# A change to a kernel

A Trainium2 kernel in Tile. Each change is traced through the code before it is run; then its result is given, and at the end why.

## The inputs

From the reference program:

~~~python
D_MODEL = 1024
BATCH = 1
SEQ = 256
DEPTH = 2
MEM_LEN = 256
CONV_WIDTH = 256
CONV_K = 3
RET_HEADS = 4
RET_QK_DIM = 64
RET_V_DIM = 128
RET_CHUNK = 128
RET_QK = RET_HEADS * RET_QK_DIM
RET_V = RET_HEADS * RET_V_DIM
ROPE_BASE = 10000.0
SG_GROUPS = 4
SG_GROUP_DIM = 64
SG_WIDTH = SG_GROUPS * SG_GROUP_DIM
SG_CHUNK = 128
N_BRANCH = 3
XA_HEADS = 4
XA_HEAD_DIM = D_MODEL // XA_HEADS
D_FF = -(-8 * D_MODEL // (3 * 256)) * 256
EPS = 1e-6
IN_WIDTHS = (CONV_WIDTH, CONV_WIDTH, CONV_WIDTH,
             RET_QK, RET_QK, RET_V, RET_V,
             2 * SG_WIDTH,
             N_BRANCH * D_MODEL)
IN_COLS = int(sum(IN_WIDTHS))
IN_SPLITS = [int(s) for s in np.cumsum(IN_WIDTHS)[:-1]]
kernel_name = "hybrid_conv_retention_sgu_xattn_block"
_drawn_inputs = setup_inputs
def setup_inputs(seed: int = 0) -> dict:
    key = jax.random.key(seed)
    ks = jax.random.split(key, 32)
    L = DEPTH
    f32 = jnp.float32
    def w(k, shape, fan_in):
        return jax.random.normal(k, shape, f32) * (fan_in ** -0.5)
    def gain(k, shape):
        return 1.0 + 0.02 * jax.random.normal(k, shape, f32)
    return {
        "x": jax.random.normal(ks[0], (BATCH, SEQ, D_MODEL), f32),
        "mem": jax.random.normal(ks[1], (BATCH, MEM_LEN, D_MODEL), f32),
        "norm_mix": gain(ks[2], (L, D_MODEL)),
        "w_in": w(ks[3], (L, D_MODEL, IN_COLS), D_MODEL),
        "conv_w": 0.5 * jax.random.normal(ks[4], (L, CONV_K, CONV_WIDTH), f32),
        "w_a_out": w(ks[5], (L, CONV_WIDTH, D_MODEL), CONV_WIDTH),
        "ret_gn": gain(ks[6], (L, RET_V)),
        "w_b_out": w(ks[7], (L, RET_V, D_MODEL), RET_V),
        "sg_ln": gain(ks[8], (L, SG_WIDTH)),
        "sg_w": w(ks[9], (L, SG_GROUPS, SG_CHUNK, SG_CHUNK), SG_CHUNK),
        "sg_b": 1.0 + 0.1 * jax.random.normal(ks[10], (L, SG_GROUPS, SG_CHUNK), f32),
        "w_c_out": w(ks[11], (L, SG_WIDTH, D_MODEL), SG_WIDTH),
        "w_o": w(ks[12], (L, D_MODEL, D_MODEL), D_MODEL),
        "norm_xa": gain(ks[13], (L, D_MODEL)),
        "norm_mem": gain(ks[14], (L, D_MODEL)),
        "xa_q": w(ks[15], (L, D_MODEL, D_MODEL), D_MODEL),
        "xa_k": w(ks[16], (L, D_MODEL, D_MODEL), D_MODEL),
        "xa_v": w(ks[17], (L, D_MODEL, D_MODEL), D_MODEL),
        "xa_o": w(ks[18], (L, D_MODEL, D_MODEL), D_MODEL),
        "norm_ffn": gain(ks[19], (L, D_MODEL)),
        "w1": w(ks[20], (L, D_MODEL, D_FF), D_MODEL),
        "w3": w(ks[21], (L, D_MODEL, D_FF), D_MODEL),
        "w2": w(ks[22], (L, D_FF, D_MODEL), D_FF),
        "final_norm": gain(ks[23], (D_MODEL,)),
    }
def setup_inputs(seed=0):
    import zlib
    import numpy as np
    out = dict(_drawn_inputs(seed))
    spreads = {}
    factors = {'ret_gn': 6.311,
     'sg_ln': 8.0,
     'norm_xa': 8.0,
     'norm_mem': 8.0,
     'norm_ffn': 3.065,
     'final_norm': 2.906}
    for name, (base, spread) in spreads.items():
        noise = np.random.default_rng([zlib.crc32(name.encode()), seed]).standard_normal(out[name].shape)
        drawn = base * np.exp(spread * noise) if base else spread * noise
        out[name] = __import__('jax').numpy.asarray(drawn.astype(out[name].dtype))
    for name, factor in factors.items():
        out[name] = (out[name] * factor).astype(out[name].dtype)
    return out
~~~

## The kernel

This version passes the check below. Lines that stand in the diff are not repeated here, as marked.

~~~python
import math
from contextlib import ExitStack
import numpy as np
import concourse.bass as bass
import concourse.tile as tile
from concourse import mybir
from concourse.masks import make_identity
from concourse._compat import with_exitstack
F32 = mybir.dt.float32
F32R = mybir.dt.float32r
AF = mybir.ActivationFunctionType
ALU = mybir.AluOpType
AX = mybir.AxisListType
P = 128
D = 1024
S = 256
L = 2
KT = D // P
# ... lines 19 to 28 stand in the diff
    nc = tc.nc
    V, A, G, T = nc.vector, nc.scalar, nc.gpsimd, nc.tensor
    const = ctx.enter_context(tc.tile_pool(name="const", bufs=1))
# ... lines 32 to 38 stand in the diff
    def f32(t):
        return t.bitcast(F32)
# ... lines 41 to 88 stand in the diff
        else:
# ... lines 90 to 213 stand in the diff
            r = slice(64 * (h % 2), 64 * (h % 2) + 64)
            hp = h // 2
            T.matmul(ps[:, 0:256], qkT[r, 1, hp, 0:P], qkT[r, 0, hp, :], start=True, stop=True)
# ... lines 217 to 238 stand in the diff
        su = mb[:, 10].rearrange("p (b d) -> p b d", b=2)
# ... lines 240 to 253 stand in the diff
        rs8 = wrk.tile([P, 8], F32, tag="rs8", name="rs8")
        os_ = []
        for b in range(2):
            ps = pss.tile([P, 512], F32, tag="sm", name=f"o{l}_{b}")
            os_.append(ps)
            for h in range(4):
                hs = slice(h * P, (h + 1) * P)
                T.matmul(ps[:, hs], scT[:, h, b * P:(b + 1) * P], vs[:, 0, hs], start=True, stop=(b == 0))
                if b:
                    T.matmul(ps[:, hs], scT[:, h, 256:384], vs[:, 1, hs], start=False, stop=True)
            for h in range(4):
                V.bn_stats(st8[:, 4 * b + h], ps[:, h * P:(h + 1) * P])
                V.bn_aggr(mv8[:, 4 * b + h], st8[:, 4 * b + h])
        A.activation(rs8, mv8[:, :, 1], AF.Sqrt, bias=eps)
        V.reciprocal(rs8, rs8)
        for b in range(2):
            for h in range(4):
                i = 4 * b + h
                V.tensor_scalar(rr[:, b, h], os_[b][:, h * P:(h + 1) * P], mv8[:, i, 0:1], rs8[:, i:i + 1],
# ... lines 273 to 353 stand in the diff
            pp = wrk.tile([P, 2, S], F32, tag="pp", name="pp", bufs=2)
            sm = wrk.tile([P, 2], F32, tag="sm2", name="sm2", bufs=4)
            for b in range(2):
                A.activation(pp[:, b], ps[:, b], AF.Exp, bias=mx[:, b:b + 1], scale=rs[:, 0, b:b + 1],
                             accum_out=sm[:, b:b + 1])
# ... lines 359 to 410 stand in the diff
    inv = f(10000.0) ** (-np.arange(half, dtype=f) / f(half))
    ang = (np.arange(S, dtype=f)[:, None] * inv[None, :]).astype(f).astype(np.float64)
    c, s = np.cos(ang), np.sin(ang)
    cs = np.stack([np.concatenate([c, c], 1), np.concatenate([-s, s], 1)], 1).astype(f)
    cs = cs.reshape(2, P, 2, 64).transpose(1, 0, 2, 3)
    lg = np.log(1.0 - np.exp2(-5.0 - np.arange(4)))
    m, cc = np.arange(P)[:, None], np.arange(S)[None, :]
    d = np.where(cc >= m, np.exp(lg[:, None, None] * np.maximum(cc - m, 0)), 0.0) * 0.125
    dec = d.transpose(1, 0, 2).astype(f)
    tril = (np.arange(P)[None, :] >= np.arange(P)[:, None]).astype(f)
    return np.ascontiguousarray(cs), np.ascontiguousarray(dec), tril
def _rows(w, width):
    k, n = w.shape
    return w.reshape(k // P, P, n // width, width).transpose(1, 2, 0, 3).reshape(P, -1)
# ... lines 425 to 440 stand in the diff
    import concourse.bacc as _bacc
    from concourse.bass_utils import run_bass_kernel_spmd as _run
    x = {n: np.asarray(v) for n, v in inputs.items()}
    cs, dec, tril = _tables()
    par = [_cols(x[n]) for n in ("norm_mix", "norm_xa", "norm_mem", "norm_ffn", "ret_gn")]
    par.append(_cols(x["conv_w"].reshape(L, -1)))
    par.append(x["sg_b"].transpose(2, 0, 1))
    par = np.concatenate(par, 2)
    par = np.concatenate([par, np.zeros((P, L, NPAR - par.shape[2]), np.float32)], 2)
    tok = lambda t: t[0].T.reshape(KT, P, S).transpose(1, 0, 2)
    arrays = {
        "ws": np.concatenate([_stream(x, l) for l in range(L)], 0),
        "xT": tok(x["x"]),
        "memT": tok(x["mem"]),
        "par": par,
        "gfin": x["final_norm"].reshape(KT, P).T,
        "cs": cs,
        "dec": dec,
        "tril": tril,
        "wsT": x["sg_w"].transpose(3, 0, 1, 2),
        "sgg": x["sg_ln"],
    }
    arrays = {n: np.ascontiguousarray(v) for n, v in arrays.items()}
    nc = _bacc.Bacc("TRN2", target_bir_lowering=False, num_devices=1)
    aps = {n: nc.dram_tensor(f"in_{n}", v.shape, mybir.dt.from_np(v.dtype), kind="ExternalInput").ap()
           for n, v in arrays.items()}
    out = nc.dram_tensor("out_0", (P, KT, S), F32, kind="ExternalOutput").ap()
    with tile.TileContext(nc) as tc:
        decoder_trunk(tc, aps, out)
    r = _run(nc, [{f"in_{n}": v for n, v in arrays.items()}], core_ids=[0])
    o = r.results[0]["out_0"]
    return np.ascontiguousarray(o.transpose(1, 0, 2).reshape(D, S).T).reshape(1, S, D)
~~~

## The check

Each version is built for the chip and then run in the instruction-level simulator with its race detector on. The run must end, and the outputs must be finite and agree with the reference within bounds. A version can fail by a data race, a semaphore race, a deadlock, NaN or inf, wrong values, a read of memory that it has not written, or a refusal by the build. The simulator fills memory that was never written with NaN and refuses most reads of bytes that still belong to an earlier tile. Tile gives a tile its slot at its first write; tiles of one tag take their slots in the order in which the code first writes them, while other ready work may be reordered; a deadlock over slots is found when the kernel is built.

## Change 1, to the kernel above

~~~diff
--- before.py
+++ after.py
@@ -19,10 +19,10 @@
 FF = 2816
 FT = FF // P
 EPS = 1e-6
-RAWW = 1024
 TW = 1024
 LAYER_COLS = 163840
 NPAR = 48
+WARM = 10
 IN = dict(ax=0, ac=256, ab=512, q=768, k=1024, v=1280, g=1792, z=2304, gates=2816)
 @with_exitstack
 def decoder_trunk(ctx: ExitStack, tc: tile.TileContext, a, out):
@@ -32,7 +32,7 @@
     res = ctx.enter_context(tc.tile_pool(name="res", bufs=1))
     wts = ctx.enter_context(tc.tile_pool(name="wts", bufs=3))
     wrk = ctx.enter_context(tc.tile_pool(name="wrk", bufs=2))
-    psm = ctx.enter_context(tc.tile_pool(name="psm", bufs=4, space=bass.MemoryType.PSUM))
+    psm = ctx.enter_context(tc.tile_pool(name="psm", bufs=2, space=bass.MemoryType.PSUM))
     pss = ctx.enter_context(tc.tile_pool(name="pss", bufs=4, space=bass.MemoryType.PSUM))
     def tt(e, o, x, y, op):
         e.tensor_tensor(o, x, y, op=op)
@@ -41,48 +41,65 @@
     def mid(t, n):
         return t.unsqueeze(1).broadcast_to([t.shape[0], n, t.shape[1]])
     ws = a["ws"]
-    state = dict(pos=0, hi=None, lo=None, raw=None)
+    state = dict(pos=0, hi=None, lo=None)
+    later = []
     def weights(cols):
         pos = state["pos"]
-        if pos % RAWW == 0:
-            state["raw"] = wts.tile([P, RAWW], F32, tag="raw", name=f"raw{pos}", bufs=5)
-            nc.sync.dma_start(state["raw"], ws[pos // RAWW])
         if pos % TW == 0:
-            r = state["raw"][:, pos % RAWW: pos % RAWW + TW]
+            raw = wts.tile([P, TW], F32, tag="raw", name=f"raw{pos}", bufs=5)
+            nc.sync.dma_start(raw, ws[pos // TW])
+            if pos >= 3 * TW and later:
+                later.pop(0)()
             state["hi"] = wts.tile([P, TW], F32R, tag="hi", name=f"hi{pos}", bufs=4)
             state["lo"] = wts.tile([P, TW], F32R, tag="lo", name=f"lo{pos}", bufs=4)
-            A.activation(state["hi"], r, AF.Copy)
-            tt(V, state["lo"], r, f32(state["hi"]), ALU.subtract)
+            A.activation(state["hi"], raw, AF.Copy)
+            tt(V, state["lo"], raw, f32(state["hi"]), ALU.subtract)
         o = pos % TW
         state["pos"] = pos + cols
         return state["hi"][:, o:o + cols], state["lo"][:, o:o + cols]
-    def acc_T(rows, xh, xl, k, first, last):
-        wh, wl = weights(2 * P * len(rows))
-        for b, ps in enumerate(rows):
-            for i in range(2):
-                n = 2 * b + i
-                w1, w2 = wh[:, n * P:(n + 1) * P], wl[:, n * P:(n + 1) * P]
-                st = first and i == 0
-                sp = last and i == 1
-                T.matmul(ps[:, i], w1, xh, start=st, stop=False, skip_group_check=True)
-                T.matmul(ps[:, i], w1, xl, start=False, stop=False, skip_group_check=True)
-                T.matmul(ps[:, i], w2, xh, start=False, stop=sp, skip_group_check=True)
-    def chunk_T(xh, xl, kt, width, name):
-        rows = [psm.tile([P, 2, S], F32, tag="mm", name=f"{name}{b}") for b in range(width // 256)]
+    def chunk_T(xs, kt, name, n=2):
+        ps = psm.tile([P, 2, 2, S], F32, tag="mm", name=name)
         for k in range(kt):
-            acc_T(rows, xh[:, k], xl[:, k], k, k == 0, k == kt - 1)
-        return rows
-    def chunk_N(xh, xl, name):
-        rows = [psm.tile([P, 512], F32, tag="mm", name=f"{name}{b}") for b in range(2)]
+            wh, wl = weights(n * P)
+            x = xs(k)
+            for i in range(n):
+                c = slice(i * P, (i + 1) * P)
+                T.matmul(ps[:, i].rearrange("p t s -> p (t s)"), wh[:, c], x.rearrange("p t s -> p (t s)"),
+                         start=(k == 0), stop=False, skip_group_check=True)
+                T.matmul(ps[:, i, 1], wl[:, c], x[:, 0], start=False, stop=(k == kt - 1), skip_group_check=True)
+        return ps
+    def chunk_N(xs, name):
+        ps = psm.tile([P, 2, 512], F32, tag="mm", name=name)
         for k in range(KT):
             wh, wl = weights(512)
-            for b, ps in enumerate(rows):
+            x = xs(k)
+            for b in range(2):
                 sl = slice(b * P, (b + 1) * P)
-                T.matmul(ps, xh[:, k, sl], wh, start=(k == 0), stop=False)
-                T.matmul(ps, xl[:, k, sl], wh, start=False, stop=False)
-                T.matmul(ps, xh[:, k, sl], wl, start=False, stop=(k == KT - 1))
-        return rows
-    def split(hi, lo, x, scale=None):
+                T.matmul(ps[:, b], x[:, 0, sl], wh, start=(k == 0), stop=False)
+                T.matmul(ps[:, b], x[:, 1, sl], wh, start=False, stop=False)
+                T.matmul(ps[:, b], x[:, 0, sl], wl, start=False, stop=(k == KT - 1))
+        return ps
+    def chunk_y(xs, kt, name):
+        ps = pss.tile([P, 2, S], F32, tag="sm", name=name)
+        for k in range(kt):
+            wh, wl = weights(256)
+            x = xs(k)
+            for i in range(2):
+                c = slice(i * P, (i + 1) * P)
+                T.matmul(ps[:, i], wh[:, c], x[:, 0], start=(k == 0 and i == 0), stop=False, skip_group_check=True)
+                T.matmul(ps[:, i], wh[:, c], x[:, 1], start=False, stop=False, skip_group_check=True)
+                T.matmul(ps[:, i], wl[:, c], x[:, 0], start=False, stop=(k == kt - 1 and i == 1),
+                         skip_group_check=True)
+        return ps
+    def of(t, k0=0):
+        return lambda k: t[:, k0 + k]
+    def summed(ps, n=2, bufs=4):
+        t = wrk.tile([P, 2, S], F32, tag="ev", name="ev", bufs=bufs)[:, 0:n]
+        A.activation(t, ps[:, 0:n, 1], AF.Copy)
+        tt(V, t, ps[:, 0:n, 0], t, ALU.add)
+        return t
+    def split(hl, x, scale=None):
+        hi, lo = (hl[:, 0], hl[:, 1]) if len(hl.shape) == 3 else (hl[:, :, 0], hl[:, :, 1])
         if scale is None:
             A.activation(hi, x, AF.Copy)
             tt(V, lo, x, f32(hi), ALU.subtract)
@@ -90,124 +107,126 @@
             A.activation(hi, x, AF.Copy, scale=scale)
             V.scalar_tensor_tensor(lo, x, scale, f32(hi), ALU.mult, ALU.subtract)
     xT = res.tile([P, KT, S], F32, name="xT")
+    xs = res.tile([P, KT, 2, S], F32R, name="xs")
     par = const.tile([P, L, NPAR], F32, name="par")
-    gfin = const.tile([P, KT], F32, name="gfin")
     A.dma_start(par, a["par"])
     for j in range(4):
-        A.dma_start(xT[:, 2 * j:2 * j + 2], a["xT"][:, 2 * j:2 * j + 2])
+        (nc.sync if j < 1 else A).dma_start(xT[:, 2 * j:2 * j + 2], a["xT"][:, 2 * j:2 * j + 2])
+    ones = const.tile([P, P], F32, name="ones")
+    V.memset(ones, 1.0)
+    eps = const.tile([P, 1], F32, name="eps")
+    V.memset(eps, EPS)
+    warm = pss.tile([P, 512], F32, tag="sm", name="warm")
+    for i in range(WARM):
+        T.matmul(warm[:, 0:P], ones, ones, start=(i == 0), stop=(i == WARM - 1))
+    ident = const.tile([P, P], F32, name="ident")
+    make_identity(nc, ident)
     cs = const.tile([P, 2, 2, 64], F32, name="cs")
     dec = const.tile([P, 4, S], F32, name="dec")
     tril = const.tile([P, P], F32, name="tril")
     sgg = const.tile([P, L, 256], F32, name="sgg")
-    G.dma_start(cs, a["cs"])
-    G.dma_start(dec, a["dec"])
-    G.dma_start(tril, a["tril"])
-    G.dma_start(sgg, a["sgg"].partition_broadcast(P))
-    G.dma_start(gfin, a["gfin"])
-    ident = const.tile([P, P], F32, name="ident")
-    make_identity(nc, ident)
-    ones = const.tile([P, P], F32, name="ones")
-    V.memset(ones, 1.0)
-    eps = const.tile([P, 1], F32, name="eps")
-    V.memset(eps, EPS)
+    gfin = const.tile([P, KT], F32, name="gfin")
+    for t, n in ((cs, "cs"), (dec, "dec"), (tril, "tril"), (gfin, "gfin")):
+        later.append(lambda t=t, n=n: nc.sync.dma_start(t, a[n]))
+    later.append(lambda: nc.sync.dma_start(sgg, a["sgg"].partition_broadcast(P)))
     def param(l, name):
         o, n = dict(g_mix=(0, 8), g_xa=(8, 8), g_mem=(16, 8), g_ffn=(24, 8), gn=(32, 4),
                     conv=(36, 6), sgb=(42, 4))[name]
         return par[:, l, o:o + n]
     def add_squares(acc, x, first):
+        sq = wrk.tile([P, 2, S], F32, tag="sq", name="sq", bufs=2)
+        tt(G, sq, x, x, ALU.mult)
         if first:
-            tt(G, acc, x, x, ALU.mult)
+            tt(G, acc, sq[:, 0], sq[:, 1], ALU.add)
         else:
-            sq = wrk.tile([P, 2, S], F32, tag="sq", name="sq", bufs=1)
-            tt(G, sq, x, x, ALU.mult)
-            tt(G, acc, acc, sq, ALU.add)
-    def rstd_rows(acc, name, rb=None):
+            for i in range(2):
+                tt(G, acc, acc, sq[:, i], ALU.add)
+    def rstd_rows(accs, name, rb=None):
         ps = pss.tile([P, 512], F32, tag="sm", name=f"{name}_ps")
-        for i in range(2):
-            T.matmul(ps[:, :S], ones, acc[:, i], start=(i == 0), stop=(i == 1))
+        for i, acc in enumerate(accs):
+            T.matmul(ps[:, :S], ones, acc, start=(i == 0), stop=(i == len(accs) - 1))
         if rb is None:
             rb = wrk.tile([P, S], F32, tag="rb", name=name, bufs=2)
         A.activation(rb, ps[:, :S], AF.Sqrt, scale=1.0 / D, bias=eps)
         V.reciprocal(rb, rb)
         return rb
-    def rstd_cols(acc, name):
-        ps = pss.tile([P, 512], F32, tag="sm", name=f"{name}_ps")
-        for b in range(2):
-            for i in range(2):
-                T.matmul(ps[:, b:b + 1], acc[:, i, b * P:(b + 1) * P], ones[:, 0:1],
-                         start=(i == 0), stop=(i == 1))
+    def columns(rb, name):
+        ps = pss.tile([P, 2, P], F32, tag="sm", name=f"{name}_ps")
+        for b in range(2):
+            T.transpose(ps[:, b], rb[:, b * P:(b + 1) * P], ident)
         rn = wrk.tile([P, 2], F32, tag="rn", name=name, bufs=2)
-        A.activation(rn, ps[:, 0:2], AF.Sqrt, scale=1.0 / D, bias=eps)
-        V.reciprocal(rn, rn)
+        V.tensor_copy(rn, ps[:, :, 0])
         return rn
-    xh = res.tile([P, KT, S], F32R, name="xh")
-    xl = res.tile([P, KT, S], F32R, name="xl")
     def prepare(j, acc, gain):
         for n in (2 * j, 2 * j + 1):
-            split(xh[:, n], xl[:, n], xT[:, n], gain[:, n:n + 1])
+            split(xs[:, n], xT[:, n], gain[:, n:n + 1])
         add_squares(acc, xT[:, 2 * j:2 * j + 2], j == 0)
     def new_acc(name):
-        return wrk.tile([P, 2, S], F32, tag="acc", name=name, bufs=2)
-    def residual(rows, c, acc, gain, scale=None):
-        for b, ps in enumerate(rows):
-            j = 2 * c + b
-            x = xT[:, 2 * j:2 * j + 2]
-            if scale is None:
-                tt(V, x, ps, x, ALU.add)
-            else:
-                t = wrk.tile([P, 2, S], F32, tag="ev", name="xt", bufs=4)
-                tt(V, t, ps, mid(scale, 2), ALU.mult)
-                tt(V, x, t, x, ALU.add)
-            if gain is not None:
-                prepare(j, acc, gain)
-            else:
-                add_squares(acc, x, j == 0)
-    def transposes(src, nf, name):
-        outs = []
-        for f in range(0, nf, 2):
-            ps = pss.tile([P, 2, S], F32, tag="sm", name=f"{name}{f}")
-            for i in range(2):
-                for b in range(2):
-                    T.transpose(ps[:, i, b * P:(b + 1) * P], src[:, b, (f + i) * P:(f + i + 1) * P], ident)
-            outs.append(ps)
-        return outs
+        return wrk.tile([P, S], F32, tag="acc", name=name, bufs=2)
+    def residual(ps, j, scale=None):
+        x = xT[:, 2 * j:2 * j + 2]
+        t = summed(ps)
+        if scale is not None:
+            tt(V, t, t, mid(scale, 2), ALU.mult)
+        tt(V, x, t, x, ALU.add)
+    def transposes(src, f, name):
+        ps = pss.tile([P, 2, S], F32, tag="sm", name=f"{name}{f}")
+        for i in range(2):
+            for b in range(2):
+                T.transpose(ps[:, i, b * P:(b + 1) * P], src[:, b, (f + i) * P:(f + i + 1) * P], ident)
+        return ps
     acc = new_acc("acc0")
     for j in range(4):
         prepare(j, acc, param(0, "g_mix"))
-    macc = new_acc("macc")
-    for j in range(4):
-        m2 = wrk.tile([P, 2, S], F32, tag="ev", name="m2", bufs=4)
-        G.dma_start(m2, a["memT"][:, 2 * j:2 * j + 2])
-        add_squares(macc, m2, j == 0)
     rm = const.tile([P, S], F32, name="rm")
-    rstd_rows(macc, "rm", rm)
     for l in range(L):
-        rb = rstd_rows(acc, f"rb_mix{l}")
-        rn = rstd_cols(acc, f"rn_mix{l}")
+        mb = wrk.tile([P, 11, 512], F32, tag="B", name=f"mixb{l}", bufs=1)
+        mm_ = wrk.tile([P, 8, 512], F32, tag="M", name=f"mixm{l}", bufs=1)
+        mo = wrk.tile([P, 8, 2, S], F32R, tag="op", name=f"mo{l}", bufs=2)
+        def pair(x):
+            return x.rearrange("p b (h d) -> p b h d", h=8)
+        qk = chunk_N(of(xs), f"qk{l}")
+        rb = rstd_rows([acc], f"rb_mix{l}")
+        rn = columns(rb, f"rn_mix{l}")
         r2 = wrk.tile([P, S], F32, tag="r2", name=f"r2{l}", bufs=1)
         tt(G, r2, rb, rb, ALU.mult)
-        wm = wrk.tile([P, 4, P], F32, tag="wm", name="wm", bufs=1)
-        G.dma_start(wm, a["wsT"][:, l])
-        tt(G, wm, wm, mid(tril, 4), ALU.mult)
-        mb = wrk.tile([P, 11, 512], F32, tag="B", name=f"mixb{l}", bufs=1)
-        mm_ = wrk.tile([P, 8, 512], F32, tag="M", name=f"mixm{l}", bufs=1)
-        def pair(x):
-            return x.rearrange("p b (h d) -> p b h d", h=8)
-        qk = chunk_N(xh, xl, f"qk{l}")
         t, ra, rbb = pair(mb[:, 0:2]), pair(mb[:, 2:4]), pair(mb[:, 4:6])
         for b in range(2):
-            A.activation(t[:, b].rearrange("p h d -> p (h d)"), qk[b], AF.Copy, scale=rn[:, b:b + 1])
+            A.activation(t[:, b].rearrange("p h d -> p (h d)"), qk[:, b], AF.Copy, scale=rn[:, b:b + 1])
             tt(G, ra[:, b], t[:, b], mid(cs[:, b, 0], 8), ALU.mult)
             tt(G, rbb[:, b, :, 0:32], t[:, b, :, 32:64], mid(cs[:, b, 1, 0:32], 8), ALU.mult)
             tt(G, rbb[:, b, :, 32:64], t[:, b, :, 0:32], mid(cs[:, b, 1, 32:64], 8), ALU.mult)
             tt(G, ra[:, b], ra[:, b], rbb[:, b], ALU.add)
-        vv = chunk_N(xh, xl, f"v{l}")
+        vv = chunk_N(of(xs), f"v{l}")
         vs = mm_[:, 0:2]
         for b in range(2):
-            A.activation(vs[:, b], vv[b], AF.Copy, scale=rn[:, b:b + 1])
+            A.activation(vs[:, b], vv[:, b], AF.Copy, scale=rn[:, b:b + 1])
+        zz = chunk_N(of(xs), f"z{l}")
+        zt = mb[:, 8:10]
+        for b in range(2):
+            A.activation(zt[:, b], zz[:, b], AF.Gelu_apprx_tanh, scale=rn[:, b:b + 1])
         qkT = mb[:, 6:8].rearrange("p i (f s) -> p i f s", f=2)
-        for i, ps in enumerate(transposes(ra.rearrange("p b h d -> p b (h d)"), 4, f"qkT{l}")):
-            A.activation(qkT[:, i], ps, AF.Copy)
+        for i in range(2):
+            A.activation(qkT[:, i], transposes(ra.rearrange("p b h d -> p b (h d)"), 2 * i, f"qkT{l}"), AF.Copy)
+        wm = wrk.tile([P, 4, P], F32, tag="wm", name="wm", bufs=1)
+        G.dma_start(wm, a["wsT"][:, l])
+        tt(G, wm, wm, mid(tril, 4), ALU.mult)
+        st6 = wrk.tile([P, 2, 6], F32, tag="st6", name="st6")
+        mv2 = wrk.tile([P, 2, 2], F32, tag="mv2", name="mv2")
+        for b in range(2):
+            V.bn_stats(st6[:, b], zt[:, b, 256:512])
+            V.bn_aggr(mv2[:, b], st6[:, b])
+        rs2 = wrk.tile([P, 2], F32, tag="rs2", name="rs2")
+        A.activation(rs2, mv2[:, :, 1], AF.Sqrt, bias=eps)
+        V.reciprocal(rs2, rs2)
+        vn = mm_[:, 7].rearrange("p (b d) -> p b d", b=2)
+        for b in range(2):
+            V.tensor_scalar(vn[:, b], zt[:, b, 256:512], mv2[:, b, 0:1], rs2[:, b:b + 1], ALU.subtract, ALU.mult)
+        tt(G, vn, vn, mid(sgg[:, l], 2), ALU.mult)
+        gg = chunk_N(of(xs), f"g{l}")
+        sg = mm_[:, 5:7]
+        for b in range(2):
+            A.activation(sg[:, b], gg[:, b], AF.Silu, scale=rn[:, b:b + 1])
         scT = mm_[:, 2:5].rearrange("p i s -> p (i s)").rearrange("p (h s) -> p h s", h=4)
         for h in range(4):
             ps = pss.tile([P, 512], F32, tag="sm", name=f"sc{l}_{h}")
@@ -217,22 +236,7 @@
             T.matmul(ps[:, 256:384], qkT[r, 1, hp, P:S], qkT[r, 0, hp, P:S], start=True, stop=True)
             tt(V, scT[:, h, 0:256], ps[:, 0:256], dec[:, h], ALU.mult)
             tt(V, scT[:, h, 256:384], ps[:, 256:384], dec[:, h, 0:P], ALU.mult)
-        zz = chunk_N(xh, xl, f"z{l}")
-        zt = mb[:, 8:10]
-        for b in range(2):
-            A.activation(zt[:, b], zz[b], AF.Gelu_apprx_tanh, scale=rn[:, b:b + 1])
-        st6 = wrk.tile([P, 2, 6], F32, tag="st6", name="st6")
-        mv2 = wrk.tile([P, 2, 2], F32, tag="mv2", name="mv2")
-        for b in range(2):
-            V.bn_stats(st6[:, b], zt[:, b, 256:512])
-            V.bn_aggr(mv2[:, b], st6[:, b])
-        rs2 = wrk.tile([P, 2], F32, tag="rs2", name="rs2")
-        A.activation(rs2, mv2[:, :, 1], AF.Sqrt, bias=eps)
-        V.reciprocal(rs2, rs2)
-        vn = mm_[:, 7].rearrange("p (b d) -> p b d", b=2)
-        for b in range(2):
-            V.tensor_scalar(vn[:, b], zt[:, b, 256:512], mv2[:, b, 0:1], rs2[:, b:b + 1], ALU.subtract, ALU.mult)
-        tt(G, vn, vn, mid(sgg[:, l], 2), ALU.mult)
+        tx = summed(chunk_T(of(xs), KT, f"ax{l}"))
         vm = pss.tile([P, 4, 2, 64], F32, tag="sm", name=f"vm{l}")
         for g in range(4):
             T.matmul(vm[:, g], wm[:, g], vn[:, :, g * 64:(g + 1) * 64], start=True, stop=True)
@@ -240,14 +244,17 @@
         for g in range(4):
             sl = slice(g * 64, (g + 1) * 64)
             V.scalar_tensor_tensor(su[:, :, sl], vm[:, g], param(l, "sgb")[:, g:g + 1], zt[:, :, sl], ALU.add, ALU.mult)
-        oph = wrk.tile([P, 8, S], F32R, tag="oph", name=f"moh{l}", bufs=2)
-        opl = wrk.tile([P, 8, S], F32R, tag="opl", name=f"mol{l}", bufs=2)
-        (ps,) = transposes(su, 2, f"suT{l}")
-        split(oph[:, 6:8], opl[:, 6:8], ps)
-        gg = chunk_N(xh, xl, f"g{l}")
-        sg = mm_[:, 5:7]
-        for b in range(2):
-            A.activation(sg[:, b], gg[b], AF.Silu, scale=rn[:, b:b + 1])
+        zp = wrk.tile([P, 2, S + 2], F32, tag="zp", name="zp", bufs=1)
+        G.memset(zp[:, :, 0:2], 0.0)
+        tt(G, tx, tx, mid(r2, 2), ALU.mult)
+        tc_ = summed(chunk_T(of(xs), KT, f"ac{l}"))
+        tt(G, zp[:, :, 2:], tc_, tx, ALU.mult)
+        yc = mb[:, 5].rearrange("p (i s) -> p i s", i=2)
+        cw = param(l, "conv")
+        for i in range(2):
+            V.tensor_scalar_mul(yc[:, i], zp[:, i, 2:], cw[:, 4 + i:5 + i])
+            V.scalar_tensor_tensor(yc[:, i], zp[:, i, 1:S + 1], cw[:, 2 + i:3 + i], yc[:, i], ALU.mult, ALU.add)
+            V.scalar_tensor_tensor(yc[:, i], zp[:, i, 0:S], cw[:, i:i + 1], yc[:, i], ALU.mult, ALU.add)
         rr = mb[:, 0:2].rearrange("p b (h d) -> p b h d", h=4)
         st8 = wrk.tile([P, 8, 6], F32, tag="st8", name="st8")
         mv8 = wrk.tile([P, 8, 2], F32, tag="mv8", name="mv8")
@@ -273,81 +280,72 @@
                                 ALU.subtract, ALU.mult)
             rv = rr[:, b].rearrange("p h d -> p (h d)")
             tt(G, rv, rv, sg[:, b], ALU.mult)
-        for i, ps in enumerate(transposes(rr.rearrange("p b h d -> p b (h d)"), 4, f"rT{l}")):
-            for j in range(2):
-                f = 2 * i + j
-                split(oph[:, 2 + f], opl[:, 2 + f], ps[:, j], param(l, "gn")[:, f:f + 1])
-        pax, pac = chunk_T(xh, xl, KT, 512, f"axc{l}")
-        tx = mb[:, 4].rearrange("p (i s) -> p i s", i=2)
-        tt(V, tx, pax, mid(r2, 2), ALU.mult)
-        zp = wrk.tile([P, 2, S + 2], F32, tag="zp", name="zp", bufs=1)
-        G.memset(zp[:, :, 0:2], 0.0)
-        tt(V, zp[:, :, 2:], pac, tx, ALU.mult)
-        yc = mb[:, 5].rearrange("p (i s) -> p i s", i=2)
-        cw = param(l, "conv")
-        for i in range(2):
-            V.tensor_scalar_mul(yc[:, i], zp[:, i, 2:], cw[:, 4 + i:5 + i])
-            V.scalar_tensor_tensor(yc[:, i], zp[:, i, 1:S + 1], cw[:, 2 + i:3 + i], yc[:, i], ALU.mult, ALU.add)
-            V.scalar_tensor_tensor(yc[:, i], zp[:, i, 0:S], cw[:, i:i + 1], yc[:, i], ALU.mult, ALU.add)
-        (pab,) = chunk_T(xh, xl, KT, 256, f"ab{l}")
-        tb = tx
-        tt(V, tb, pab, mid(rb, 2), ALU.mult)
+        tb = summed(chunk_T(of(xs), KT, f"ab{l}"))
+        tt(G, tb, tb, mid(rb, 2), ALU.mult)
         tt(G, yc, yc, tb, ALU.mult)
-        split(oph[:, 0:2], opl[:, 0:2], yc)
+        split(mo[:, 0:2], yc)
+        split(mo[:, 6:8], transposes(su, 0, f"suT{l}"))
         gs = wrk.tile([P, 24, S], F32, tag="A", name=f"gs{l}", bufs=1)
-        for c in range(6):
-            for b, ps in enumerate(chunk_T(xh, xl, KT, 512, f"gt{l}_{c}")):
-                n = 4 * c + 2 * b
-                tt(V, gs[:, n:n + 2], ps, mid(rb, 2), ALU.mult)
-                A.activation(gs[:, n:n + 2], gs[:, n:n + 2], AF.Sigmoid)
-        mgh = wrk.tile([P, 8, S], F32R, tag="oph", name=f"mgh{l}", bufs=2)
-        mgl = wrk.tile([P, 8, S], F32R, tag="opl", name=f"mgl{l}", bufs=2)
+        for c in range(12):
+            t = summed(chunk_T(of(xs), KT, f"gt{l}_{c}"))
+            tt(V, t, t, mid(rb, 2), ALU.mult)
+            A.activation(gs[:, 2 * c:2 * c + 2], t, AF.Sigmoid)
+            if c == 1:
+                for i in range(2):
+                    ps = transposes(rr.rearrange("p b h d -> p b (h d)"), 2 * i, f"rT{l}")
+                    for j in range(2):
+                        f = 2 * i + j
+                        split(mo[:, 2 + f], ps[:, j], param(l, "gn")[:, f:f + 1])
+        if l == 0:
+            macc = new_acc("macc")
+            for j in range(4):
+                m2 = wrk.tile([P, 2, S], F32, tag="ev", name="m2", bufs=4)
+                nc.sync.dma_start(m2, a["memT"][:, 2 * j:2 * j + 2])
+                add_squares(macc, m2, j == 0)
+            rstd_rows([macc], "rm", rm)
+        mg = wrk.tile([P, 8, 2, S], F32R, tag="op", name=f"mg{l}", bufs=2)
         for c in range(4):
             ev = []
             for br, (k0, kn) in enumerate(((0, 2), (2, 4), (6, 2))):
-                (ps,) = chunk_T(oph[:, k0:k0 + kn], opl[:, k0:k0 + kn], kn, 256, f"y{l}_{c}_{br}")
+                ps = chunk_y(of(mo, k0), kn, f"y{l}_{c}_{br}")
                 e = wrk.tile([P, 2, S], F32, tag="ev", name="ye", bufs=4)
                 tt(V, e, ps, gs[:, 8 * br + 2 * c: 8 * br + 2 * c + 2], ALU.mult)
                 ev.append(e)
-            tt(V, ev[0], ev[0], ev[1], ALU.add)
+            tt(G, ev[0], ev[0], ev[1], ALU.add)
             tt(V, ev[0], ev[0], ev[2], ALU.add)
-            split(mgh[:, 2 * c:2 * c + 2], mgl[:, 2 * c:2 * c + 2], ev[0])
-        acc = new_acc(f"acc_xa{l}")
-        for c in range(2):
-            residual(chunk_T(mgh, mgl, KT, 512, f"wo{l}_{c}"), c, acc, param(l, "g_xa"))
-        mmt = wrk.tile([P, 2, KT, S], F32R, tag="M", name=f"mmt{l}", bufs=1)
-        mmh, mml = mmt[:, 0], mmt[:, 1]
+            split(mg[:, 2 * c:2 * c + 2], ev[0])
+        mmt = wrk.tile([P, KT, 2, S], F32R, tag="M", name=f"mmt{l}", bufs=1)
         for j in range(4):
             m2 = wrk.tile([P, 2, S], F32, tag="ev", name="m2", bufs=4)
-            G.dma_start(m2, a["memT"][:, 2 * j:2 * j + 2])
+            nc.sync.dma_start(m2, a["memT"][:, 2 * j:2 * j + 2])
             tt(G, m2, m2, mid(rm, 2), ALU.mult)
             for n in range(2):
-                split(mmh[:, 2 * j + n], mml[:, 2 * j + n], m2[:, n], param(l, "g_mem")[:, 2 * j + n:2 * j + n + 1])
-        qh = wrk.tile([P, 8, S], F32R, tag="oph", name=f"qh{l}", bufs=2)
-        ql = wrk.tile([P, 8, S], F32R, tag="opl", name=f"ql{l}", bufs=2)
-        for c in range(2):
-            for b, ps in enumerate(chunk_T(xh, xl, KT, 512, f"q{l}_{c}")):
-                n = 4 * c + 2 * b
-                split(qh[:, n:n + 2], ql[:, n:n + 2], ps)
-        rn = rstd_cols(acc, f"rn_xa{l}")
-        rs = wrk.tile([P, 2, 2], F32, tag="rs", name=f"rs{l}", bufs=1)
-        V.tensor_scalar_mul(rs[:, 0], rn, 1.0 / 16.0)
-        V.tensor_scalar_mul(rs[:, 1], rn, -1.0 / 16.0)
-        kv = wrk.tile([P, 16, S], F32R, tag="A", name=f"kT{l}", bufs=1)
-        kh, kl = kv[:, 0:8], kv[:, 8:16]
-        for c in range(2):
-            for b, ps in enumerate(chunk_T(mmh, mml, KT, 512, f"k{l}_{c}")):
-                n = 4 * c + 2 * b
-                split(kh[:, n:n + 2], kl[:, n:n + 2], ps)
+                split(mmt[:, 2 * j + n], m2[:, n], param(l, "g_mem")[:, 2 * j + n:2 * j + n + 1])
+        acc = new_acc(f"acc_xa{l}")
+        for j in range(4):
+            residual(chunk_T(of(mg), KT, f"wo{l}_{j}"), j)
+            prepare(j, acc, param(l, "g_xa"))
+        kv = wrk.tile([P, 8, 2, S], F32R, tag="A", name=f"kT{l}", bufs=1)
+        for j in range(4):
+            split(kv[:, 2 * j:2 * j + 2], summed(chunk_T(of(mmt), KT, f"k{l}_{j}")))
+        qx = wrk.tile([P, 8, 2, S], F32R, tag="op", name=f"qx{l}", bufs=2)
+        for j in range(4):
+            split(qx[:, 2 * j:2 * j + 2], summed(chunk_T(of(xs), KT, f"q{l}_{j}")))
+            if j == 0:
+                rn = columns(rstd_rows([acc], f"rb_xa{l}"), f"rn_xa{l}")
+                rs = wrk.tile([P, 2, 2], F32, tag="rs", name=f"rs{l}", bufs=1)
+                V.tensor_scalar_mul(rs[:, 0], rn, 1.0 / 16.0)
+                V.tensor_scalar_mul(rs[:, 1], rn, -1.0 / 16.0)
+        pt = wrk.tile([P, 8, 2, S], F32R, tag="op", name=f"pt{l}", bufs=2)
         def scores(h):
             ps = pss.tile([P, 2, S], F32, tag="sm", name=f"s{l}_{h}")
             for b in range(2):
                 sl = slice(b * P, (b + 1) * P)
                 for d in range(2):
                     n = 2 * h + d
-                    T.matmul(ps[:, b], qh[:, n, sl], kh[:, n], start=(d == 0), stop=False)
-                    T.matmul(ps[:, b], ql[:, n, sl], kh[:, n], start=False, stop=False)
-                    T.matmul(ps[:, b], qh[:, n, sl], kl[:, n], start=False, stop=(d == 1))
+                    T.matmul(ps[:, b], qx[:, n, 0, sl], kv[:, n, 0], start=(d == 0), stop=False)
+                    T.matmul(ps[:, b], qx[:, n, 1, sl], kv[:, n, 0], start=False, stop=False)
+                    T.matmul(ps[:, b], qx[:, n, 0, sl], kv[:, n, 1], start=False, stop=(d == 1))
             mx = wrk.tile([P, 2], F32, tag="mx", name="mx", bufs=4)
             V.reduce_max(mx, ps, axis=AX.X)
             tt(V, mx, mx, rs[:, 1], ALU.mult)
@@ -359,52 +357,74 @@
             V.reciprocal(sm, sm)
             for b in range(2):
                 V.tensor_scalar_mul(pp[:, b], pp[:, b], sm[:, b:b + 1])
-            (ps2,) = transposes(pp, 2, f"pT{l}_{h}")
-            split(pth[:, 2 * h:2 * h + 2], ptl[:, 2 * h:2 * h + 2], ps2)
-        pth = wrk.tile([P, 8, S], F32R, tag="oph", name=f"pth{l}", bufs=2)
-        ptl = wrk.tile([P, 8, S], F32R, tag="opl", name=f"ptl{l}", bufs=2)
-        for h in range(4):
-            scores(h)
+            return pp
+        def turned(h, pp):
+            split(pt[:, 2 * h:2 * h + 2], transposes(pp, 0, f"pT{l}_{h}"))
         vt = wrk.tile([P, 2, 2, D], F32R, tag="B", name=f"vt{l}", bufs=1)
-        vh, vl = vt[:, 0], vt[:, 1]
         for c in range(2):
-            for b, ps in enumerate(chunk_N(mmh, mml, f"xv{l}_{c}")):
-                sl = slice(512 * c, 512 * c + 512)
-                split(vh[:, b, sl], vl[:, b, sl], ps)
-        oh = wrk.tile([P, 8, S], F32R, tag="oph", name=f"oh{l}", bufs=2)
-        ol = wrk.tile([P, 8, S], F32R, tag="opl", name=f"ol{l}", bufs=2)
+            pps = [scores(2 * c), scores(2 * c + 1)]
+            ps = chunk_N(of(mmt), f"xv{l}_{c}")
+            for b in range(2):
+                split(vt[:, b, :, 512 * c:512 * c + 512], ps[:, b])
+            for i in range(2):
+                turned(2 * c + i, pps[i])
+        ox = wrk.tile([P, 8, 2, S], F32R, tag="op", name=f"ox{l}", bufs=2)
         for h in range(4):
             ps = pss.tile([P, 2, S], F32, tag="sm", name=f"av{l}_{h}")
             for d in range(2):
                 ns = slice((2 * h + d) * P, (2 * h + d + 1) * P)
                 for b in range(2):
                     m = 2 * h + b
-                    T.matmul(ps[:, d], vh[:, b, ns], pth[:, m], start=(b == 0), stop=False)
-                    T.matmul(ps[:, d], vh[:, b, ns], ptl[:, m], start=False, stop=False)
-                    T.matmul(ps[:, d], vl[:, b, ns], pth[:, m], start=False, stop=(b == 1))
-            split(oh[:, 2 * h:2 * h + 2], ol[:, 2 * h:2 * h + 2], ps)
+                    T.matmul(ps[:, d], vt[:, b, 0, ns], pt[:, m, 0], start=(b == 0), stop=False)
+                    T.matmul(ps[:, d], vt[:, b, 0, ns], pt[:, m, 1], start=False, stop=False)
+                    T.matmul(ps[:, d], vt[:, b, 1, ns], pt[:, m, 0], start=False, stop=(b == 1))
+            split(ox[:, 2 * h:2 * h + 2], ps)
         acc = new_acc(f"acc_ffn{l}")
-        for c in range(2):
-            residual(chunk_T(oh, ol, KT, 512, f"xo{l}_{c}"), c, acc, param(l, "g_ffn"))
-        rb = rstd_rows(acc, f"rb_ffn{l}")
-        ah = wrk.tile([P, FT, S], F32R, tag="A", name=f"ah{l}", bufs=1)
-        al = wrk.tile([P, FT, S], F32R, tag="B", name=f"al{l}", bufs=1)
-        for c in range(FT // 2):
-            p1, p3 = chunk_T(xh, xl, KT, 512, f"f{l}_{c}")
-            t1 = wrk.tile([P, 2, S], F32, tag="ev", name="t1", bufs=4)
-            tt(V, t1, p1, mid(rb, 2), ALU.mult)
-            A.activation(t1, t1, AF.Silu)
-            tt(V, t1, p3, t1, ALU.mult)
-            split(ah[:, 2 * c:2 * c + 2], al[:, 2 * c:2 * c + 2], t1)
+        for j in range(4):
+            residual(chunk_T(of(ox), KT, f"xo{l}_{j}"), j)
+            prepare(j, acc, param(l, "g_ffn"))
+        half = FT // 2
+        a2 = [wrk.tile([P, half, 2, S], F32R, tag=t, name=f"a{t}{l}", bufs=1) for t in ("A", "B")]
+        def hidden(k):
+            return a2[k // half][:, k % half]
+        for c in range(FT):
+            ps = chunk_T(of(xs), KT, f"f{l}_{c}")
+            if c == 0:
+                rb = rstd_rows([acc], f"rb_ffn{l}")
+            t = summed(ps)
+            tt(V, t[:, 0], t[:, 0], rb, ALU.mult)
+            A.activation(t[:, 0], t[:, 0], AF.Silu)
+            tt(G, t[:, 0], t[:, 0], t[:, 1], ALU.mult)
+            split(hidden(c), t[:, 0])
         acc = new_acc(f"acc_out{l}")
-        for c in range(2):
-            rows = chunk_T(ah, al, FT, 512, f"w2{l}_{c}")
-            residual(rows, c, acc, param(l + 1, "g_mix") if l + 1 < L else None, rb)
-    rb = rstd_rows(acc, "rb_fin")
-    for n in range(KT):
-        V.scalar_tensor_tensor(xT[:, n], xT[:, n], gfin[:, n:n + 1], rb, ALU.mult, ALU.mult)
-        if n % 2:
-            nc.sync.dma_start(out[:, n - 1:n + 1], xT[:, n - 1:n + 1])
+        if l + 1 < L:
+            for j in range(4):
+                residual(chunk_T(hidden, FT, f"w2{l}_{j}"), j, rb)
+                prepare(j, acc, param(l + 1, "g_mix"))
+    for j in range(3):
+        residual(chunk_T(hidden, FT, f"w2_{j}"), j, rb)
+        add_squares(acc, xT[:, 2 * j:2 * j + 2], j == 0)
+    lastsq = wrk.tile([P, 2, S], F32, tag="sq", name="lastsq", bufs=2)
+    for n in (6, 7):
+        t = summed(chunk_T(hidden, FT, f"w2_{n}", 1), 1)[:, 0]
+        tt(V, t, t, rb, ALU.mult)
+        tt(V, xT[:, n], t, xT[:, n], ALU.add)
+        A.activation(lastsq[:, n - 6], xT[:, n], AF.Square)
+        if n == 6:
+            tt(G, acc, acc, lastsq[:, 0], ALU.add)
+            for m in range(7):
+                V.tensor_scalar_mul(xT[:, m], xT[:, m], gfin[:, m:m + 1])
+    rf = rstd_rows([acc, lastsq[:, 1]], "rb_fin")
+    tt(V, xT[:, 0:2], xT[:, 0:2], mid(rf, 2), ALU.mult)
+    tt(G, xT[:, 2], xT[:, 2], rf, ALU.mult)
+    tt(G, xT[:, 3], xT[:, 3], rf, ALU.mult)
+    nc.sync.dma_start(out[:, 0:2], xT[:, 0:2])
+    tt(V, xT[:, 4:6], xT[:, 4:6], mid(rf, 2), ALU.mult)
+    A.dma_start(out[:, 4:6], xT[:, 4:6])
+    tt(V, xT[:, 6], xT[:, 6], rf, ALU.mult)
+    V.scalar_tensor_tensor(xT[:, 7], xT[:, 7], gfin[:, 7:8], rf, ALU.mult, ALU.mult)
+    nc.sync.dma_start(out[:, 6:8], xT[:, 6:8])
+    A.dma_start(out[:, 2:4], xT[:, 2:4])
 def _tables():
     f = np.float32
     half = 32
@@ -425,16 +445,18 @@
 def _stream(x, l):
     w = x["w_in"][l]
     c = lambda n, m: w[:, IN[n]:IN[n] + m]
-    parts = [_rows(c("q", 512), 512), _rows(c("v", 512), 512), _rows(c("z", 512), 512), _rows(c("g", 512), 512),
-             _rows(c("ax", 512), 512), _rows(c("ab", 256), 256), _rows(c("gates", 3 * D), 512)]
+    parts = [_rows(c(n, 512), 512) for n in ("q", "v", "z", "g")]
+    parts += [_rows(c(n, 256), 256) for n in ("ax", "ac", "ab")] + [_rows(c("gates", 3 * D), 256)]
     br = [_rows(x[n][l], 256).reshape(P, 4, -1) for n in ("w_a_out", "w_b_out", "w_c_out")]
     parts.append(np.concatenate(br, 2).reshape(P, -1))
-    parts += [_rows(x[n][l], 512) for n in ("w_o", "xa_q", "xa_k", "xa_v", "xa_o")]
-    w13 = np.stack([_rows(x[n][l], 256).reshape(P, FT // 2, KT, 256) for n in ("w1", "w3")], 3)
-    parts += [w13.reshape(P, -1), _rows(x["w2"][l], 512)]
+    parts += [_rows(x[n][l], m) for n, m in (("w_o", 256), ("xa_k", 256), ("xa_q", 256), ("xa_v", 512), ("xa_o", 256))]
+    w13 = np.stack([_rows(x[n][l], P).reshape(P, FT, KT, P) for n in ("w1", "w3")], 3)
+    parts.append(w13.reshape(P, -1))
+    w2 = x["w2"][l]
+    parts += [_rows(w2, 256)] if l + 1 < L else [_rows(w2[:, :768], 256), _rows(w2[:, 768:], P)]
     s = np.concatenate(parts, 1)
     assert s.shape[1] == LAYER_COLS, s.shape
-    return s.reshape(P, -1, RAWW).transpose(1, 0, 2)
+    return s.reshape(P, -1, TW).transpose(1, 0, 2)
 def _cols(v):
     return v.reshape(L, -1, P).transpose(2, 0, 1)
 def kernel(**inputs):
~~~

### Trace

1. The hunks in order.
 - Constants: `RAWW` goes, `WARM = 10` comes.
 - Pools: `psm` goes from 4 to 2 bufs, `pss` stays at 4.
 - `weights`: one DMA per 1024 columns, plus a `later` list of deferred loads.
 - `chunk_T`/`chunk_N`: two-bank tiles. `chunk_y`: one bank in `sm`. New `summed`, and `split` on an interleaved hi/lo axis.
 - Setup: `xs`, `warm`, deferred `cs, dec, tril, gfin, sgg`.
 - Norms: `acc` is [P,S], `columns` replaces `rstd_cols`.
 - Layer body: reordered; tags `op`, `A`, `B`, `M`, `ev`, `sq`, `rb`, `acc`.
 - Tail: last w2 columns one at a time, four output DMAs.
 - `_stream`: new widths and order.

2. PSUM. `psm.tile([P, 2, 2, S])` is 2·2·256·4 = 4096 bytes, two banks; two bufs make 4. `pss` holds 4 one-bank slots (`[P, 2, P]` is 1 KiB and pads to a bank). Total 8 of 8. For bank i the 512-wide matmul fills exactly 2 KiB, which meets the one-bank limit.

3. Does the accumulation in `chunk_T` survive its flags? At k=0, i=0: `ps[:, 0]` with start writes [wh·xh | wh·xl] and sets the bits of all 512 columns. Then `wl·x[:, 0]` with `start=False` adds onto `ps[:, 0, 1]`. i=1 is another bank, so its start cannot clear bank 0. At k=7 there is no start and both add. The Trainium skill's PSUM page limits a `first_mm` clear to the bank of the output, so nothing is lost. `summed` adds halves 0 and 1, giving all three terms. The stop lands only on half 1, but in the same bank, and both calls carry `skip_group_check=True`; `last_mm` has no hardware effect.

4. `chunk_y` holds both i in one bank. Start occurs only at `k == 0 and i == 0`. The first i=1 matmul finds its columns' bits clear and overwrites, then accumulates. Correct for kn = 2 and 4.

5. `summed`: ScalarE copies `ps[:, 0:n, 1]` to SBUF, then VectorE adds `ps[:, 0:n, 0]` and the SBUF `t`. That is one PSUM input per VectorE instruction, which is legal. The read spans two banks with a stride of 512 floats; the advanced page allows several banks in one instruction. With n=1 only `ps[:, 0]` is read, and only that was written.

6. Do weight slices straddle a tile or run out of step with `_stream`?
 - Columns: q,v,z,g 4·4096 = 16384; ax, ac, ab 6144; gates 24576; branches 8192; five square matrices 40960; w1/w3 45056; w2 22528. The sum is 163840 = `LAYER_COLS`.
 - Consumption order: qk, v, z, g, ax, ac, ab, gates, y, wo, k, q, xv, xo, f, w2. The parts list reads the same, `xa_k` before `xa_q` included, with 512 among the five square matrices only for `xa_v`.
 - w1/w3: stacking on axis 3 gives [P,22,8,2,128], so each 256-slice is w1 then w3, matching `t[:, 0]` and `t[:, 1]`.
 - Last layer: 3·22·256 = 16896 = 16.5·1024, then 44 slices of 128 starting at offset 512. 128 divides 512, so no slice crosses. 16896 + 5632 = 22528.

7. Deferred loads, the moved writes. At pos 3072 `cs` is loaded, inside the qk chunk (positions 0 to 3072), before `ra` reads it. At 4096, 5120, 6144 and 7168 come `dec`, `tril`, `gfin` and `sgg`, all inside the v chunk. `tril` is first read at `wm` after zz, `sgg` at `vn` after that, `dec` in the score loop, `gfin` in the tail. The lambdas bind `t=t, n=n`, and `sgg` is never rebound. Every write precedes its first read in program order, so the dependency exists.

8. `split` shapes. `xs[:, n]` and `hidden(c)` are [P,2,S], so the axis-1 branch applies. `mo[:, 0:2]`, `kv`, `qx`, `pt` and `ox` slices are 4-D, so `hl[:, :, 0]` is [P,2,S], equal to the source. `vt[:, b, :, 512c:512c+512]` is [P,2,512] against `ps[:, b]` of 512. Consumers read `vt[:, b, 0, ns]` and `pt[:, m, 0]`, the same layout.

9. Norms. `acc` receives `sq[:, 0] + sq[:, 1]` at j=0, then each half later; the single ones-matmul sums partitions. That row value is the same on every output partition, so after `T.transpose` column 0 is the value per token. `rn = ps[:, :, 0]` is [P,2]. ident and rb are both F32, and both transposes only overwrite. `ident` is made before the layers.

10. Mixer contents. `tx` = ax·r2 and `zp` = ac·tx. `tx`, `tc_`, `tb` are SBUF tiles in `ev`, so their GpSimd operations touch no PSUM. `yc = mb[:, 5]` reuses `rbb`'s rows after `ra` has consumed them in code order. `rr` on rows 0:2 is read by the transposes at c == 1; `mo[:, 2:6]` is filled before `chunk_y`, and `mo[:, 0:2]` and `mo[:, 6:8]` earlier. All of `mo` is written before it is read. `rm` is computed at l == 0 before `mmt` uses it.

11. Slots, by first write.
 - `op` with 2: mo, mg, qx (needs mo, finished at y), pt (needs mg, finished at wo), ox (needs qx, finished at the last scores), next mo (needs pt).
 - `A`: gs, kv, a2[0]. `B`: mb, vt, a2[1], whose first write is c=11, after av. `M`: mm_, mmt.
 - `rb` with 2: rb_mix, rb_xa, rb_ffn. rb_ffn takes rb_mix's slot after the gates, and no third one is live.
 - `pp` with 2: `pps` holds two and both are turned before the next pair.
 - `sm` with 4: `os_` holds two. `warm` has no reader and is free after its last matmul.
 - `ev` with 4: three live in a branch trip.

12. Could the memT DMA now on `nc.sync` block weights in a cycle? It waits for an `ev` slot whose holder lies earlier in the code and needs only earlier raw tiles. `raw` keeps code order, and no holder needs a load placed behind that DMA in the code. No cycle is found.

13. Two live psum accumulators: does qk's evacuation starve? It needs `rn`, which needs `sm` slots and matmuls placed before v; v takes the second `mm` slot and z waits for qk. No circular wait.

14. Tail. Loop j=0..2 sums six rows; n=6 adds `lastsq[:, 0]`. The `tensor_scalar_mul` over m in 0..6 follows `A.activation(lastsq[:, 0], xT[:, 6], AF.Square)` in code, so the write waits for that read. `lastsq[:, 1]` enters as the second matmul of `rf`. Rows 0–6 then get rf; row 7 gets gfin and rf together. The four DMAs cover 0:2, 4:6, 6:8 and 2:4, each after its multiplies. No further `sq` tile claims the slot of `lastsq`.

15. Scale in FFN: silu(w1·rb) times unscaled w3, with the missing rb applied in `residual(..., rb)`. Correct for both layers; `hidden` after the loop still names layer 1's tiles.

16. SBUF. `xs` 16384 bytes replaces xh and xl; `op` 32768 replaces `oph`+`opl`; `acc` falls by 2048 and `sq` rises by 2048; `A` stays at 24576, `B` at 22528, `M` at 16384. No growth.

17. Weighing: no fault was found. The riskiest new access is the 512-wide start matmul followed by an add on half the bank, closed by `start=(k == 0)` per bank i and the second call's `start=False`. Next is the deferred constant loads, closed by `if pos >= 3 * TW and later`. What remains is builder behaviour around the two-bank tile. The forecast is a pass.

Verdict before the run: it passes the check (chance of passing: 90 in 100).

### Result

The version passed the check.

## Why change 1 passed

A near version read memory that it had not written, or went out of bounds:

~~~text
RuntimeError: Attempt to read data for sbuf tensor cs_101 (id: 12) accessed memory that's uninitialized
~~~

From that version to this one:

~~~diff
--- before.py
+++ after.py
@@ -49,5 +49,5 @@
             raw = wts.tile([P, TW], F32, tag="raw", name=f"raw{pos}", bufs=5)
             nc.sync.dma_start(raw, ws[pos // TW])
-            if pos >= 4 * TW and later:
+            if pos >= 3 * TW and later:
                 later.pop(0)()
             state["hi"] = wts.tile([P, TW], F32R, tag="hi", name=f"hi{pos}", bufs=4)
~~~

The load of `cs` could most easily have broken. The old kernel issued `G.dma_start(cs, a["cs"])` during setup. The change puts it first in `later`, and only `weights` pops that list, at most once per new raw tile.

The qk call of `chunk_N` takes 8 slices of 512 columns, so raw tiles open at positions 0, 1024, 2048 and 3072. With `if pos >= 3 * TW and later:` the pop at 3072 issues the load of `cs` inside that call. The first read, `tt(G, ra[:, b], t[:, b], mid(cs[:, b, 0], 8), ALU.mult)`, comes later in the code, so Tile sees a write and then a read and orders them.

The near version's only printed difference is `4 * TW`. Its first pop is at 4096, the first slice of the v call, after the code that reads `cs`. No write precedes the read, and the simulator reports `cs_101` as uninitialized.

The deciding rule comes from the code and the language's dependency tracking: waits follow the order in which the code traces accesses, so a load traced after its reader cannot feed it. The message confirms the missing write. The other four loads fall at 4096, 5120, 6144 and 7168, inside the v call and before their readers.

On a chip. No chip run of this version is shown, and a pass in the simulator leaves that open.

The trace in hindsight. Step 7 decided it. It placed the `cs` load at 3072, "inside the qk chunk", before `ra` reads it; the recount agrees, with the other four in the v call. It did not say that, 3072 being the last raw tile of that call, one step of `TW` breaks it. The stream sum of 163840, the 8 PSUM banks and the SBUF tag sizes also recount correctly. The pass settles, for the simulator, the doubt of step 17 about the two-bank tile and the slot cycles asked about in steps 12 and 13. Step 17 ranked the half-bank accumulation above the deferred loads, while the near version's run shows how small the margin of the loads was.

To carry over. When setup loads are deferred into a counted helper, list the counter value at which each load is issued and check that it comes, in code order, before the first read of that tile, the first load in the list above all.
